# A change to a kernel

A Trainium2 kernel in raw Bass. Each change is traced through the code before it is run; then its result is given, and at the end why.

## The inputs

From the reference program:

~~~python
D_MODEL = 1024
BATCH = 1
SEQ = 1024
DEPTH = 1
DEC_BATCH = 1
DEC_SEQ = 64
PAST_LEN = 2048
CHUNK = 64
Q_BLOCK = 128
MIX_WIDTH = D_MODEL
DIFF_WIDTH = MIX_WIDTH // 2
SB_WIDTH = MIX_WIDTH - DIFF_WIDTH
DIFF_HEADS = 4
DIFF_QK_DIM = 64
DIFF_V_DIM = DIFF_WIDTH // DIFF_HEADS
DIFF_QK_WIDTH = DIFF_HEADS * 2 * DIFF_QK_DIM
SB_HEADS = 8
SB_HEAD_DIM = SB_WIDTH // SB_HEADS
IN_WIDTH = 2 * DIFF_QK_WIDTH + DIFF_WIDTH + 3 * SB_WIDTH
D_FF = -(-8 * D_MODEL // (3 * 256)) * 256
RMS_EPS = 1e-6
NEG_INF = -1e30
kernel_name = 'hymba_diff_stickbreak_stream_step'
_drawn_inputs = setup_inputs
def setup_inputs(seed: int = 0) -> dict:
    key = jax.random.key(seed)
    ks = jax.random.split(key, 20)
    f32 = jnp.float32
    nrm = lambda k, shape, scale: jax.random.normal(k, shape, f32) * scale
    return {
        'x_prompt': nrm(ks[0], (BATCH, SEQ, D_MODEL), 1.0),
        'x_sample': nrm(ks[1], (DEC_BATCH, DEC_SEQ, D_MODEL), 1.0),
        'cache_diff_k': nrm(ks[2], (DEPTH, DEC_BATCH, PAST_LEN, DIFF_HEADS, 2 * DIFF_QK_DIM), 1.0),
        'cache_diff_v': nrm(ks[3], (DEPTH, DEC_BATCH, PAST_LEN, DIFF_HEADS, DIFF_V_DIM), 1.0),
        'cache_sb_k': nrm(ks[4], (DEPTH, DEC_BATCH, PAST_LEN, SB_HEADS, SB_HEAD_DIM), 1.0),
        'cache_sb_v': nrm(ks[5], (DEPTH, DEC_BATCH, PAST_LEN, SB_HEADS, SB_HEAD_DIM), 1.0),
        'norm_attn_g': 1.0 + nrm(ks[6], (DEPTH, D_MODEL), 0.02),
        'w_in': nrm(ks[7], (DEPTH, D_MODEL, IN_WIDTH), D_MODEL ** -0.5),
        'lambda_q1': nrm(ks[8], (DEPTH, DIFF_QK_DIM), 0.1),
        'lambda_k1': nrm(ks[9], (DEPTH, DIFF_QK_DIM), 0.1),
        'lambda_q2': nrm(ks[10], (DEPTH, DIFF_QK_DIM), 0.1),
        'lambda_k2': nrm(ks[11], (DEPTH, DIFF_QK_DIM), 0.1),
        'diff_subln_g': 1.0 + nrm(ks[12], (DEPTH, DIFF_V_DIM), 0.02),
        'w_out': nrm(ks[13], (DEPTH, MIX_WIDTH, D_MODEL), MIX_WIDTH ** -0.5),
        'norm_ffn_g': 1.0 + nrm(ks[14], (DEPTH, D_MODEL), 0.02),
        'w_gate': nrm(ks[15], (DEPTH, D_MODEL, D_FF), D_MODEL ** -0.5),
        'w_up': nrm(ks[16], (DEPTH, D_MODEL, D_FF), D_MODEL ** -0.5),
        'w_down': nrm(ks[17], (DEPTH, D_FF, D_MODEL), D_FF ** -0.5),
        'norm_final_g': 1.0 + nrm(ks[18], (D_MODEL,), 0.02),
    }
def setup_inputs(seed=0):
    import zlib
    import numpy as np
    out = dict(_drawn_inputs(seed))
    spreads = {}
    factors = {'norm_attn_g': 2.734,
     'lambda_k1': 8.0,
     'lambda_q2': 8.0,
     'diff_subln_g': 6.046,
     'norm_ffn_g': 4.566,
     'norm_final_g': 8.402,
     'cache_diff_k': 8.0,
     'cache_diff_v': 8.0}
    for name, (base, spread) in spreads.items():
        noise = np.random.default_rng([zlib.crc32(name.encode()), seed]).standard_normal(out[name].shape)
        drawn = base * np.exp(spread * noise) if base else spread * noise
        out[name] = __import__('jax').numpy.asarray(drawn.astype(out[name].dtype))
    for name, factor in factors.items():
        out[name] = (out[name] * factor).astype(out[name].dtype)
    return out
~~~

## The kernel

This version passes the check below. Parts that the changes do not touch are left out, as marked.

~~~python
import itertools
import math
from contextlib import ExitStack
import concourse.bass as bass
from concourse import mybir
F32 = mybir.dt.float32
F32R = mybir.dt.float32r
ALU = mybir.AluOpType
ACT = mybir.ActivationFunctionType
AX = mybir.AxisListType
P = 128
CHUNK = 64
# ... lines 13 to 15 left out
BANK = 512
# ... lines 17 to 34 left out
def project(nc, t):
    dec, seq = t["dec"], t["seq"]
# ... lines 37 to 41 left out
    HT = seq // 2
    TT = HT // P
# ... lines 44 to 46 left out
    NPROD = 7
    NG = t["w_in"].shape[1] // (2 * BANK)
    M = NPROD * NG
# ... lines 50 to 53 left out
    for _ in range(NG - 1):
# ... lines 55 to 57 left out
    later = [(side, n) for n in range(4, M) for side in "ab"]
# ... lines 59 to 61 left out
    first_unit = [("q", 0), ("q", 1), ("k", 0), ("k", 1)]
    high_order += sum(n_parts[1:], []) + ["both"] + first_parts + later + first_unit
    low_order = [("w", 0), ("w", 1)] + n_parts[0] + [("own", 2), ("own", 3)] + [("w", k) for k in range(2, KD)]
    low_order += sum(n_parts[1:], []) + ["both"] + first_parts + later + first_unit
    sum_order = ["both", ("t1", 0), ("s1", 0), ("s1", 1), ("s1", 2), ("t2", 0), ("s1", 3)]
    sum_order += [("s2", r) for r in range(TT)] + ["s3", ("t3", 0), ("t4", 0), "s4"]
    sum_order += [(kind, g) for g in range(1, NG) for kind in ("t1", "t2", "t3", "t4")]
    copy_order = [("p1", 0, r) for r in range(TT)]
    copy_order += [x for g in range(NG) for x in
                   ([("p1", g, r) for r in range(TT)] if g else []) + [("sample", 2 * g)] +
                   [("p5", g, r) for r in range(TT)] + [("sample", 2 * g + 1)]]
    high, low, sum_of, copy_of = ({what: n + 1 for n, what in enumerate(order_of)}
                                  for order_of in (high_order, low_order, sum_order, copy_order))
    with ExitStack() as ctx:
        def sbuf(name, shape, dtype=F32):
            return ctx.enter_context(nc.sbuf_tensor(name, shape, dtype))
        def psum(name, shape):
            return ctx.enter_context(nc.psum_tensor(name, shape, F32))
        def sem(name):
            return ctx.enter_context(nc.semaphore(name))
        a_raw = sbuf("a_raw", [P, 7, HK, HT])
        a11, a12, a22, s3, s1, s2, s4 = (a_raw[:, j] for j in range(7))
# ... lines 84 to 95 left out
        squares, g_sb = (s4.rearrange("p a n -> p (a n)")[:, j * D:(j + 1) * D] for j in range(2))
        out_sb = t["staging"][:, 0:TT * BANK].rearrange("p (s n) -> p s n", n=BANK)
        ps_proj = psum("ps_proj", [P, NBANK, BANK])
        ps_s = psum("ps_s", [P, 3, BANK])
        x_loaded = [t["x_first_loaded"]] + [sem(f"x_loaded{i}") for i in range(1, 3)]
        w_first_loaded = [sem(f"w_first_loaded{i}") for i in range(4)]
        w_more_loaded = [sem(f"w_more_loaded{i}") for i in range(2)]
        g_loaded = sem("g_loaded")
        squared = sem("squared")
        rstd_done = sem("rstd_done")
        normed = sem("normed")
        turned = sem("turned")
        n_raw = sem("n_raw")
        highs_done = sem("highs_done")
        lows_done = sem("lows_done")
        sums_made = sem("sums_made")
        projected = sem("projected")
        copied = sem("copied")
        added = sem("added")
        summed = sem("summed")
        steps_cleared = sem("steps_cleared")
        steps_loaded, steps_stored = t["steps_loaded"], t["steps_stored"]
        steps_made = sem("steps_made")
# ... lines 119 to 128 stand in the diff
            return x[:, j * BANK:min((j + 1) * BANK, x.shape[1])]
        first_scale = QSCALE / SLOPES[0]
        def slot(n):
            x = t["shared"][:, n % 2 * 4 * HK * BANK:(n % 2 + 1) * 4 * HK * BANK]
            return [x[:, j * HK * BANK:(j + 1) * HK * BANK].rearrange("p (k n) -> p k n", k=HK) for j in range(4)]
        def factors(n):
            g, q = divmod(n, NPROD)
            b11, b21, b12, b22, t2 = (w_raw[:, s] for s in PLACES[g])
            return ((a11, b11), (a12, b21), (s1, b11), (s2, t2), (s3, b12), (a22, b21), (s4, b22))[q]
        def landed(g, b):
            if g:
                return w_first_loaded[b], 16 * (g + 1)
            return w_more_loaded[b - 2], 16
        def result(n, r):
            return 2 * r + n if n < 2 else TT * n + r
        result_of = {result(n, r): (n, r) for n in range(M) for r in range(TT)}
        def bank(n, r):
            return ps_proj[:, result(n, r) % NBANK]
        def done(n, r):
            return result(n, r) + 1
        def adds(n, r, last=True):
            g, q = divmod(n, NPROD)
            ahead, each = {1: (0, 1), 3: (TT, 2), 4: (3 * TT, 2), 5: (5 * TT, 1), 6: (6 * TT, 1)}[q]
            return TT * NPROD * g + ahead + each * r + (each if last else 1)
# ... lines 153 to 161 left out
        @block.sync
        def _(sp):
# ... lines 164 to 169 left out
            def load_w(g, b):
                if g:
                    sp.wait_ge(lows_done, low["b", NPROD * (g - 1) + 2 + b])
# ... lines 173 to 177 left out
            def store_half(c, n, col, upper, s):
                sp.wait_ge(added, adds(n, TT - 1))
# ... lines 180 to 183 left out
            def store_sample(m):
                sp.wait_ge(summed, m + 1)
# ... lines 186 to 199 left out
            def load_first_unit():
                sp.wait_ge(lows_done, low["a", M - 1])
# ... lines 202 to 216 left out
            for g in range(NG):
                more = g + 1 < NG
# ... lines 219 to 232 left out
                if g == 0:
                    sp.wait_ge(lows_done, low["both"])
# ... lines 235 to 246 left out
        @block.gpsimd
# ... lines 248 to 274 left out
        @block.scalar
        def _(act):
# ... lines 277 to 303 left out
            def copy_5(g, r):
                act.wait_ge(projected, done(NPROD * g + 2, r))
                if g:
                    act.wait_ge(added, adds(NPROD * g - 1, r))
# ... lines 308 to 310 left out
            def store(g, upper, r):
                act.wait_ge(added, adds(NPROD * g + (5 if upper else 6), r))
# ... lines 313 to 381 left out
            for n in range(2, M):
# ... lines 383 to 388 left out
                if n == M - 1:
                    nc.scalar.preload_act_table_set("natural_log_exp_and_others")
                    act.wait_ge(g_loaded, 80 + 64)
                    wait_product(act, M - 2)
                    for what in first_unit[0:3]:
                        high_unit(what)
                    store(g, 0, 0)
                    high_unit(first_unit[3])
# ... lines 397 to 400 left out
                if n + 2 < M:
# ... lines 402 to 405 left out
                if q in (5, 6):
                    for r in range(TT - 1 if n == M - 1 else 0, TT):
                        store(g, int(q == 5), r)
        @block.vector
        def _(dve):
# ... lines 411 to 419 left out
            def low_n(p):
                t0, n = rows[p]
                for j in range(2):
# ... lines 423 to 427 left out
                    nc.vector.tensor_tensor(lo, turned_values(p, j), hi.bitcast(F32), ALU.subtract).then_inc(lows_done, 1)
            def low_first(k):
                dve.wait_ge(highs_done, high["w", k])
                _, _, hi, lo = slot(k // HK)
                nc.vector.tensor_tensor(lo[:, k % HK], w_raw[:, k // HK, k % HK], hi[:, k % HK].bitcast(F32),
                                        ALU.subtract).then_inc(lows_done, 1)
# ... lines 434 to 436 left out
            def low_both():
                dve.wait_ge(highs_done, high["both"])
                hi, lo = (s_parts[:, 2 * HK:, a:a + dec] for a in (0, dec))
                nc.vector.tensor_tensor(lo, s_raw[:, 0], hi.bitcast(F32), ALU.subtract).then_inc(lows_done, 1)
# ... lines 441 to 457 left out
            def sum_t(g, k):
                b11, b21, b12, b22, t2 = (w_raw[:, s] for s in PLACES[g])
                if k == 1:
                    dve.wait_ge(lows_done, low["b", NPROD * g] if g else low["w", HK - 1])
                    dve.wait_ge(*landed(g, 2))
                    nc.vector.tensor_tensor(b11, b12, b11, ALU.subtract).then_inc(sums_made, 1)
                elif k == 2:
                    dve.wait_ge(*landed(g, 3))
                    dve.wait_ge(sums_made, sum_of["t1", g])
                    if g:
                        dve.wait_ge(lows_done, low["b", NPROD * g - 1])
# ... lines 469 to 472 left out
                else:
                    dve.wait_ge(sums_made, sum_of["t2", g])
                    dve.wait_ge(lows_done, low["b", NPROD * g + 1] if g else low["w", KD - 1])
                    nc.vector.tensor_tensor(b21, b21, t2, ALU.subtract).then_inc(sums_made, 1)
            def low_a(n, what, cols=slice(None)):
                hi, lo, _, _ = slot(n)
                dve.wait_ge(highs_done, high[what])
                nc.vector.tensor_tensor(lo[:, :, cols], factors(n)[0][:, :, cols], hi[:, :, cols].bitcast(F32),
                                        ALU.subtract).then_inc(lows_done, 1)
            def low_b(n):
                _, _, hi, lo = slot(n)
                dve.wait_ge(highs_done, high["b", n])
                nc.vector.tensor_tensor(lo, factors(n)[1], hi.bitcast(F32), ALU.subtract).then_inc(lows_done, 1)
            def low_sum(n, r):
                low_a(n, (("s1", "s2")[n - 2], r), slice(r * P, (r + 1) * P))
            def add(n, r):
# ... lines 489 to 491 left out
                if q == 1:
# ... lines 493 to 495 left out
                    nc.vector.tensor_tensor(c11[:, r], ps, c12[:, r], ALU.add).then_inc(added, 1)
                elif q == 3:
                    dve.wait_ge(copied, copy_of["p5", g, r])
                    dve.wait_ge(added, adds(NPROD * g + 1, r))
                    nc.vector.tensor_tensor(c12[:, r], ps, c12[:, r], ALU.add).then_inc(added, 1)
                    dve.wait_ge(added, adds(n, r, False))
                    nc.vector.tensor_tensor(c22[:, r], c22[:, r], c12[:, r], ALU.add).then_inc(added, 1)
                elif q == 4:
                    dve.wait_ge(added, adds(n - 1, r))
                    if g:
                        dve.wait_ge(stored[r], 32 * g)
                    nc.vector.tensor_tensor(out_sb[:, r], ps, c12[:, r], ALU.add).then_inc(added, 1)
                    dve.wait_ge(added, adds(n, r, False))
                    nc.vector.tensor_tensor(c12[:, r], ps, c22[:, r], ALU.add).then_inc(added, 1)
                elif q == 5:
                    dve.wait_ge(added, adds(n - 1, r))
                    nc.vector.tensor_tensor(out_sb[:, r], ps, out_sb[:, r], ALU.add).then_inc(added, 1)
                else:
                    dve.wait_ge(added, adds(NPROD * g + 3, r))
                    dve.wait_ge(stored[r], 32 * g + 16)
                    nc.vector.tensor_tensor(out_sb[:, r], ps, c22[:, r], ALU.add).then_inc(added, 1)
            def low_unit(what):
# ... lines 518 to 520 left out
                if kind == "q":
# ... lines 522 to 526 left out
                    nc.vector.scalar_tensor_tensor(lo, x, first_scale, hi, ALU.mult,
                                                   ALU.subtract).then_inc(lows_done, 1)
                else:
                    nc.vector.tensor_tensor(lo, ps_s[:, 2 * j], hi, ALU.subtract).then_inc(lows_done, 1)
            def add_low_rows(m):
                dve.wait_ge(copied, copy_of["sample", m])
                nc.vector.tensor_tensor(s_out[:], sample_bank(m)[dec:2 * dec], s_out[:], ALU.add).then_inc(summed, 1)
# ... lines 534 to 538 left out
            for k in (2, 3):
                nc.vector.tensor_copy(slot(0)[2][:, k], w_raw[:, 0, k]).then_inc(lows_done, 1)
            for k in (2, 3):
                dve.wait_ge(lows_done, low["own", k])
                _, _, hi, lo = slot(0)
                nc.vector.tensor_tensor(lo[:, k], w_raw[:, 0, k], hi[:, k].bitcast(F32),
                                        ALU.subtract).then_inc(lows_done, 1)
# ... lines 546 to 588 left out
            for n in range(2, M):
                g, q = divmod(n, NPROD)
                if n == M - 1:
                    low_unit(first_unit[0])
                    low_unit(first_unit[1])
                if q not in (0, 2):
                    for r in range(TT):
                        add(n, r)
                        if n == M - 1 and r < 2:
                            low_unit(first_unit[2 + r])
                if n > 2 and q in (1, 6):
                    add_low_rows(2 * g + q // 6)
                if n + 2 < M:
# ... lines 602 to 615 left out
        @block.tensor
        def _(pe):
# ... lines 618 to 627 left out
            def turn_unit(j):
                pe.wait_ge(g_loaded, 80 + 64)
                if j:
                    pe.wait_ge(summed, 2 * (NG - 1) + 1)
# ... lines 632 to 645 left out
            def free_bank(n, r):
                if result(n, r) >= NBANK:
# ... lines 648 to 651 left out
                    else:
                        pe.wait_ge(added, adds(old, row, q != 3))
                return bank(n, r)
            def multiply_sample(n):
                g, q = divmod(n, NPROD)
                j, f, first = {0: (0, 0, True), 1: (0, 1, False), 4: (1, 0, True), 6: (1, 2, False)}[q]
                if first and g:
                    pe.wait_ge(summed, 2 * (g - 1) + j + 1)
                elif n == 0:
                    pe.wait_ge(lows_done, low["n", SAMPLE, 1])
                elif n == 4:
                    pe.wait_ge(n_raw, 2 * NT)
                elif n == 6:
                    pe.wait_ge(lows_done, low["both"])
# ... lines 666 to 680 left out
            for r in range(TT):
                for k in range(KD):
# ... lines 683 to 685 left out
                    if k % HK == 0:
                        if r == TT - 1:
                            multiply_sample(n)
                        pe.wait_ge(lows_done, low["n", r, n])
                        res = free_bank(n, r)
                    if r == 0:
                        pe.wait_ge(lows_done, low["w", k])
                    last = passes(n, r, k % HK, res, k % HK == 0)
                    if k % HK == HK - 1:
                        last.then_inc(projected, 1)
            for n in range(2, M):
                g, q = divmod(n, NPROD)
                for r in range(TT):
                    if r == TT - 1 and q in (0, 1, 4, 6):
                        multiply_sample(n)
                    if n in (2, 3):
                        pe.wait_ge(lows_done, low[("s1", "s2")[n - 2], r])
                    if r == 0:
                        pe.wait_ge(lows_done, low["b", n])
                    res = free_bank(n, r)
                    for k in range(HK):
                        if n == 2 and r == 0 and k == 2:
                            turn(8, 0)
                            turn(8, 1)
                        last = passes(n, r, k, res, k == 0)
                    last.then_inc(projected, 1)
                    if n == M - 1 and r < 2:
                        turn_unit(r)
def load_mixed(t, sp, i):
    t0, n = token_tiles(t["seq"], t["dec"])[mix_order(t["seq"])[i]]
    half = t["mixed1"].shape[1]
    landed = t["m_loaded"][i % 2]
    sp.dma_start(t["md"][0:n, i % 2], t["mixed"][t0:t0 + n, 0:half]).then_inc(landed, 16)
    sp.dma_start(t["ms_raw"][:, i % 2, :, 0:n],
                 t["mixedT"].rearrange("(k p) n -> p k n", p=P)[:, :, t0:t0 + n]).then_inc(landed, 16)
    if t0 == t["seq"]:
        sp.dma_start(t["m1"], t["mixed1"][t0:t0 + n, :]).then_inc(landed, 16)
def norm_heads_dve(nc, dve, t, i):
    NT = t["seq"] // P + 1
    n = P if i < NT - 1 else t["dec"]
    NH = t["mixed1"].shape[1] // P
    combined = t["combined"]
    d = t["md"][0:n, i % 2]
    dh = d.rearrange("p (h v) -> p h v", h=NH)
    squares = t["squares_m"][0:n]
    dve.wait_ge(t["m_loaded"][i % 2], 32 * (i // 2 + 1) + (16 if i == NT - 1 else 0))
    if i == NT - 1:
        nc.vector.tensor_tensor(d, t["m1"][0:n], d, ALU.add).then_inc(t["lam_combined"], 1)
        dve.wait_ge(t["lam_combined"], 1)
    if i >= 1:
        dve.wait_ge(combined, 5 * i - 3)
    nc.vector.tensor_tensor(squares, d, d, ALU.mult).then_inc(combined, 1)
    dve.wait_ge(combined, 5 * i + 1)
    nc.vector.tensor_reduce(t["head_sq"][0:n, i % 2], squares.rearrange("p (h v) -> p h v", h=NH),
# ... lines 740 to 758 left out
def attend(nc, t):
    seq, dec, past = t["seq"], t["dec"], t["past"]
    NU, ND, SPU = 8, 4, 5
    NSTEP, SB0 = NU * SPU, ND * SPU
    LIVE = past + dec
    KW = seq + LIVE
    NB = seq // P
    HALF = (NB + 1) * P
    SLOT = 2 * HALF
    VT = NB + -(-LIVE // P)
# ... lines 769 to 786 left out
    def parts(x):
        if is_sample(x):
            return [(NB, 0, LIVE)]
# ... lines 790 to 798 left out
    def blocks(x):
        if is_sample(x):
            return [(0, k // P, 0, k, min(P, LIVE - k)) for k in range(0, LIVE, P)]
# ... lines 802 to 853 left out
        for kind, table in (("prep", prep_at), ("shift", shift_at), ("wout", wout_at)):
# ... lines 855 to 865 left out
    def slot_of(e):
        return t["raw_order"][e % RAW]
    def prep_count(piece):
        return PREPS * piece[0] + piece[1] + 1 - MADE
    def turned_count(piece):
        return (PREPS - 2) * piece[0] + sum(what != "q" for what, _, _, _ in pieces[:piece[1] + 1]) - MADE // 2
    def shift_count(piece):
        return len(SHIFTED) * (piece[0] - ND) + SHIFTED.index(piece[1]) + 1
    def raw_loads(kind, piece):
        if kind == "prep":
            return 2 if pieces[piece[1]][0] == "qk" else 1
        if kind == "shift":
            where, r, _, _ = vpieces[piece[1]]
            return 2 if where == "sample" else 3 if r == 0 else 1
        return 1
    raw_landed = []
    for e, (kind, piece) in enumerate(raw_list):
        raw_landed.append((raw_landed[e - RAW] if e >= RAW else 0) + 16 * raw_loads(kind, piece))
    t["raw_final"] = {slot_of(e): raw_landed[e] for e in range(len(raw_list))}
    with ExitStack() as ctx:
        def sbuf(name, shape, dtype=F32):
            return ctx.enter_context(nc.sbuf_tensor(name, shape, dtype))
        def psum(name, shape):
# ... lines 889 to 894 stand in the diff
        qS_lo = [sbuf(f"qS_lo{b}", [P, P], F32R)[:] for b in range(2)]
        v = [sbuf(f"v{b}", [P, VT, P])[:] for b in range(2)]
        v_last = [sbuf(f"v_last{b}", [P, NB + 1])[:] for b in range(2)]
# ... lines 898 to 908 stand in the diff
        lam_rows = sbuf("lam_rows", [P, 1])
        zero_row = sbuf("zero_row", [1, P])
        ps_z = psum("ps_z", [P, RING, BANK])
        ps_aT = psum("ps_aT", [P, 2, 4, P])
        ps_o = psum("ps_o", [P, 2, BANK])
        raw_loaded = t["raw_loaded"]
        v_near = [sem(f"v_near{b}") for b in range(2)]
        v_far = [sem(f"v_far{b}") for b in range(2)]
        v_last_loaded = [sem(f"v_last_loaded{b}") for b in range(2)]
        wo_hi_done = sem("wo_hi_done")
        wo_lo_done = sem("wo_lo_done")
        lam_dve = t["lam_dve"]
        lam_act = sem("lam_act")
        zeroed = sem("zeroed")
        tables = sem("tables")
        near_done = sem("near_done")
        lowest_scaled = sem("lowest_scaled")
        far_done = sem("far_done")
        stripes = sem("stripes")
        masks = sem("masks")
        prep_turned = sem("prep_turned")
        prep_hi = sem("prep_hi")
        prep_lo = sem("prep_lo")
        scored = sem("scored")
        biased = sem("biased")
        kept = sem("kept")
        weights = sem("weights")
        inverted = sem("inverted")
        ratio_done = sem("ratio_done")
        ready = sem("ready")
        shifted = sem("shifted")
        a_turned = sem("a_turned")
        a_copied = sem("a_copied")
# ... lines 942 to 948 stand in the diff
            return 32 if j < 2 else 80
        @block.sync
        def _(sp):
            def load_raw(e):
                kind, piece = raw_list[e]
                if e == READY:
                    for slot in range(4, 7):
                        sp.wait_ge(t["stored"][slot], t["stored_all"][slot])
                if e < RAW:
                    for slot in t["raw_order"][2:e + 1]:
                        sp.wait_ge(t["stored"][slot], t["stored_all"][slot])
                if e >= RAW:
                    old, gone = raw_list[e - RAW]
                    if old == "prep" and pieces[gone[1]][0] == "q":
                        sp.wait_ge(prep_lo, prep_count(gone))
                    elif old == "prep":
                        sp.wait_ge(prep_turned, turned_count(gone))
                    elif old == "shift":
                        sp.wait_ge(shifted, shift_count(gone))
                    else:
                        sp.wait_ge(wo_lo_done, gone + 1)
                slot, landed = raw[:, slot_of(e)], raw_loaded[slot_of(e)]
                if kind == "wout":
# ... lines 972 to 1054 left out
                    load_raw(loaded)
                    loaded += 1
                if i == FIRST:
                    load_values(0)
                if i % SPU == 1 and 0 < i and (i + 4) // SPU < NU:
                    load_values((i + 4) // SPU)
                if 0 <= i - 2:
                    store(i - 2)
                if i == NSTEP - 3:
                    sp.dma_start(t["subln"][:], t["diff_subln_g"].partition_broadcast(P)) \
                        .then_inc(t["subln_loaded"], 16)
                if NSTEP - 2 <= i < NSTEP:
                    for s in range(4):
                        sp.wait_ge(o_stored[s], 32 * len(range(s, i - 2, 4)))
                    for slot in (i - NSTEP + 2, i - NSTEP + 4):
                        kind, last = raw_list[max(e for e in range(len(raw_list)) if slot_of(e) == slot)]
                        if kind == "wout":
                            sp.wait_ge(wo_lo_done, last + 1)
                        elif kind == "shift":
                            sp.wait_ge(shifted, shift_count(last))
                        else:
                            sp.wait_ge(prep_lo, prep_count(last))
                    load_mixed(t, sp, i - NSTEP + 2)
# ... lines 1078 to 1083 stand in the diff
            for k, a in enumerate(HALVES):
# ... lines 1085 to 1090 stand in the diff
                    nc.gpsimd.memset(off, 0).then_inc(zeroed, 1)
            pool.wait_ge(zeroed, 10)
            def scale_lowest(x):
                pool.wait_ge(tables, 4)
                pool.wait_ge(biased, seg0[x + 1])
                nc.gpsimd.tensor_scalar(lowest[:, x % 4], lowest[:, x % 4], SLOPES[x // SPU], 0.0, ALU.mult,
                                        ALU.add).then_inc(lowest_scaled, 1)
            def make_masks():
                pool.wait_ge(biased, seg0[SB0])
                pool.wait_ge(tables, 4)
                nc.gpsimd.memset(near[:], 0.0).then_inc(stripes, 1)
                pool.wait_ge(stripes, 1)
                nc.gpsimd.affine_select(out=near[:, seq - P:], in_=near[:, seq - P:], compare_op=ALU.is_gt, fill=1.0,
                                        base=0, pattern=[[-1, P]], channel_multiplier=1).then_inc(masks, 1)
                pool.wait_ge(masks, 1)
                nc.gpsimd.memset(far[:], 0.0).then_inc(stripes, 1)
                pool.wait_ge(stripes, 2)
                for k, a in enumerate(HALVES):
                    pool.wait_ge(masks, k + 1)
                    nc.gpsimd.affine_select(out=far[a:a + CHUNK, past:], in_=far[a:a + CHUNK, past:],
                                            compare_op=ALU.is_gt, fill=1.0, base=0, pattern=[[-1, CHUNK]],
                                            channel_multiplier=1).then_inc(masks, 1)
                pool.wait_ge(masks, 3)
# ... lines 1114 to 1117 left out
        @block.scalar
        def _(act):
# ... lines 1120 to 1141 left out
            def exps(x, j):
# ... lines 1143 to 1145 left out
                if is_sample(x):
                    r, h, n, at, low = 0, 0, LIVE, 0, len(units(x)) - 1
                else:
                    r, h = divmod(j, 2)
                    _, off, n = parts(x)[r]
                    at, low = h * HALF + off, 4 * r + 2 * h + len(segments(n)) - 1
                act.wait_ge(lowest_scaled, x + 1)
                nc.scalar.activation(z(x, at, n), z(x, at, n), ACT.Exp, bias=lowest[:, x % 4, low:low + 1],
# ... lines 1154 to 1229 left out
        @block.vector
        def _(dve):
# ... lines 1232 to 1259 left out
            def near_distances():
                dve.wait_ge(tables, 2)
                last = near[:, seq - P:]
                nc.vector.scalar_tensor_tensor(last, last, -1.0, last, ALU.mult, ALU.max).then_inc(near_done, 1)
                dve.wait_ge(near_done, 1)
                nc.vector.memset(near[0:CHUNK, seq - CHUNK:], MASKED).then_inc(near_done, 1)
            def far_distances():
                dve.wait_ge(tables, 4)
                last = far[:, past:]
                nc.vector.scalar_tensor_tensor(last, last, -1.0, last, ALU.mult, ALU.max).then_inc(far_done, 1)
            def read_scores(x, j):
# ... lines 1271 to 1282 left out
                for h in range(banks(x)):
                    s = seg0[x] + banks(x) * j + h
                    if is_sample(x):
                        table, low = far[:, a:a + m], c
                    else:
                        at = seq - n + a
                        table, low = near[:, at:at + m], 4 * r + 2 * h + c
                    start = 3e38
                    if c:
                        dve.wait_ge(biased, s - banks(x) + 1)
                        start = lowest[:, x % 4, low - 1:low]
                    dve.wait_ge(scored, s + 1)
                    nc.vector.tensor_tensor_reduce(z(x, h * HALF + off + a, m), ps_z[:, (e + h) % RING, 0:m], table,
                                                   1.0, start, ALU.add, ALU.min,
                                                   lowest[:, x % 4, low:low + 1]).then_inc(biased, 1)
# ... lines 1298 to 1320 left out
            def survive(x, j):
                if is_sample(x):
                    at, n, mask, segs = 0, LIVE, far[:], seg0[x + 1]
                else:
                    r, h = divmod(j, 2)
                    _, off, n = parts(x)[r]
                    at, mask = h * HALF + off, near[:, seq - n:]
# ... lines 1328 to 1398 left out
        @block.tensor
        def _(pe):
# ... lines 1401 to 1410 left out
                        pe.wait_ge(biased, s)
                    else:
                        pe.wait_ge(kept, s - seg0[SB0])
            def prepare(piece):
                u, j = piece
                what = pieces[j][0]
                if what == "q":
                    return
                e = raw_of["prep", piece]
                bank = bank_of["prep", piece]
                pe.wait_ge(raw_loaded[slot_of(e)], raw_landed[e])
                release(bank)
                ps = ps_z[:, bank % RING]
                n, m = (2, dec) if what == "qk" else (4, P)
                for k in range(n):
                    last = nc.tensor.transpose(ps[:, k * P:k * P + m], raw[0:m, slot_of(e), k], t["ident"][0:m, 0:m])
                last.then_inc(prep_turned, 1)
            def score(x, j):
                u = x // SPU
                r, a, m, c = units(x)[j]
                b = parts(x)[r][0]
                e = bank_of["score", (x, j)]
                if j == 0 and x % SPU == 0 and u:
                    pe.wait_ge(prep_lo, prep_count((u, 3)))
                if j == 0 and is_sample(x):
                    pe.wait_ge(prep_lo, prep_count((u, PREPS - 1)))
                    if u < 2:
                        pe.wait_ge(zeroed, 10)
                m = max(m, WIDE)
                if is_sample(x):
                    release(e)
                    out = ps_z[:, e % RING, 0:m]
                    k_hi, k_lo = kT_hi[u % 2][:, seq + a:seq + a + m], kT_lo[u % 2][:, seq + a:seq + a + m]
                    nc.tensor.matmul(out, qS_hi[u % 2], k_hi, start=True, stop=False)
                    nc.tensor.matmul(out, qS_hi[u % 2], k_lo, start=False, stop=False)
                    nc.tensor.matmul(out, qS_lo[u % 2], k_hi, start=False, stop=True).then_inc(scored, 1)
                    return
                release(e)
                release(e + 1)
                rows = [slice(h, h + CHUNK) for h in HALVES]
                outs = [ps_z[:, (e + h) % RING, 0:m] for h in range(2)]
                q_hi = [qT_hi[u % 2][p, b * P:(b + 1) * P] for p in rows]
                q_lo = [t["even_last"][p] if u % 2 == 0 and b == NB - 1 else qT_lo[u % 2][p, b * P:(b + 1) * P]
                        for p in rows]
                k_hi, k_lo = ([k[u % 2][p, a:a + m] for p in rows] for k in (kT_hi, kT_lo))
                for h in range(2):
                    nc.tensor.matmul(outs[h], q_hi[h], k_hi[h], start=True, stop=False)
                for h in range(2):
                    nc.tensor.matmul(outs[h], q_hi[h], k_lo[h], start=False, stop=False)
                for h in range(2):
                    nc.tensor.matmul(outs[h], q_lo[h], k_hi[h], start=False, stop=True).then_inc(scored, 1)
            def turn(x, g):
# ... lines 1463 to 1477 left out
            def values(G):
# ... lines 1479 to 1484 left out
                            pe.wait_ge(v_near[u % 2], 32 * (u // 2 + 1))
                        if is_sample(x):
                            pe.wait_ge(v_far[u % 2], 80 * (u // 2 + 1))
                    elif x % SPU == 0:
                        pe.wait_ge(shifted, shift_count((u, SHIFTED[1])))
                    elif is_sample(x):
                        pe.wait_ge(shifted, shift_count((u, SHIFTED[2])))
                    if x >= 2:
                        pe.wait_ge(o_done, x - 1)
                for i, (r, k, h, _, m) in enumerate(groups(x)[g]):
                    w = aT[0:m, G % AT, i]
                    n = parts(x)[r][2]
                    first, final = k == 0, (k + 1) * P >= n
                    val = v[u % 2][0:m, (NB if is_sample(x) else 0) + k]
                    out = ps_o[:, x % 2]
                    if is_diff(x):
                        last = nc.tensor.matmul(out[:, r * P:(r + 1) * P], w, val, start=first, stop=final)
                    elif is_sample(x):
                        for a in HALVES:
                            last = nc.tensor.matmul(out[a:a + CHUNK, 0:dec], val[:, a:a + CHUNK], w[:, a:a + CHUNK],
                                                    start=first, stop=final)
                    else:
                        a = h * CHUNK
# ... lines 1508 to 1513 stand in the diff
                    for j in turned_now:
                        turn(i, j)
                    for j in turned_now:
                        if grp0[i] + j >= LAG:
                            values(grp0[i] + j - LAG)
                    for j in slots:
                        if i == NSTEP and j < LAG:
                            values(len(owner) - LAG + j)
                    for j in slots:
                        if 0 <= i + SCORE < NSTEP and j < len(units(i + SCORE)):
                            score(i + SCORE, j)
                    for piece in pieces_of(i, s):
                        prepare(piece)
def halves_of(t0, n, half):
    out = []
    for h in range(2):
        a, b = max(t0, h * half), min(t0 + n, (h + 1) * half)
        if a < b:
            out.append((h, a - h * half, a - t0, b - a))
    return out
def mix(nc, t):
    tiles = [token_tiles(t["seq"], t["dec"])[i] for i in mix_order(t["seq"])]
    NT = len(tiles)
# ... lines 1537 to 1541 left out
    with ExitStack() as ctx:
        def sbuf(name, shape, dtype=F32):
            return ctx.enter_context(nc.sbuf_tensor(name, shape, dtype))
        def psum(name, shape):
            return ctx.enter_context(nc.psum_tensor(name, shape, F32))
        def sem(name):
            return ctx.enter_context(nc.semaphore(name))
# ... lines 1549 to 1583 left out
        TH = t["half"]
# ... lines 1585 to 1588 left out
        block = ctx.enter_context(nc.Block())
        @block.sync
# ... lines 1591 to 1612 left out
        @block.gpsimd
# ... lines 1614 to 1627 left out
        @block.scalar
# ... lines 1629 to 1673 left out
        @block.vector
# ... lines 1675 to 1755 left out
        @block.tensor
# ... lines 1757 to 1847 left out
def feed(nc, t):
    seq, dec = t["seq"], t["dec"]
# ... lines 1850 to 1854 left out
    TH = t["half"]
    near = seq - TH
# ... lines 1857 to 1859 left out
    NU = NF
    NPROD = 7
    M = NPROD * NU
# ... lines 1863 to 1865 left out
    HT = seq // 2
    TT = HT // P
    GROUPS = [range(k, min(k + 4, NP)) for k in range(0, NP, 4)]
    NG = len(GROUPS)
# ... lines 1870 to 1876 left out
    def steps_until(q, k):
        return (q * NG + k // 4 + 1) * TT
    def summed(name, q, r):
        return TT * sum(name in names for names in TAKEN_BY[:q]) + r + 1
    def step_of(q, r):
        return (q * NG + NG - 1) * TT + r + 1
    def last_group(q):
        return entry_of[q, GROUPS[-1][0]]
    with ExitStack() as ctx:
        def sbuf(name, shape, dtype=F32):
            return ctx.enter_context(nc.sbuf_tensor(name, shape, dtype))
        def psum(name, shape):
            return ctx.enter_context(nc.psum_tensor(name, shape, F32))
        def sem(name):
            return ctx.enter_context(nc.semaphore(name))
# ... lines 1892 to 1978 left out
        sample_summed = sem("sample_summed")
# ... lines 1980 to 1994 left out
        block = ctx.enter_context(nc.Block())
# ... lines 1996 to 2008 left out
        @block.sync
        def _(sp):
# ... lines 2011 to 2038 left out
            def load_entry(e):
# ... lines 2040 to 2046 left out
                elif e == 3:
                    sp.wait_ge(w_lo_done, M)
# ... lines 2049 to 2053 left out
                a_raw, b_raw = raw(e)
# ... lines 2055 to 2057 left out
                sp.dma_start(a_raw, t["s_dram"][A_PLACE[q], k]).then_inc(landed, 16)
# ... lines 2059 to 2099 left out
            sp.wait_ge(w_lo_done, M)
# ... lines 2101 to 2121 left out
        @block.gpsimd
        def _(pool):
            for m in range(2, M):
# ... lines 2125 to 2145 left out
        @block.scalar
        def _(act):
# ... lines 2148 to 2159 left out
            def split_n(k):
                src = (spare, raw_n[0][0], raw_n[0][1], raw_n[1][0], raw_n[1][1])[k - 2]
                cols = slice(near if k == 2 else 0, TH)
# ... lines 2163 to 2183 left out
            def high_sample():
                act.wait_ge(sample_loaded, 16)
                nc.scalar.copy(sample[:, 0:NF, 0:dec], sample_raw).then_inc(sample_hi_done, 1)
                act.wait_ge(sample_summed, 1)
                nc.scalar.copy(sample[:, NF:, 0:dec], sample_sum).then_inc(sample_hi_done, 1)
            def square(c):
# ... lines 2190 to 2192 left out
                if i < NT - 1:
                    for name, q in (("y12", 5), ("y11", 2)) if i < TT else (("y21", NPROD - 1), ("y22", 5)):
                        act.wait_ge(corners[name], summed(name, q, i % TT))
# ... lines 2196 to 2200 left out
            for n in range(M):
# ... lines 2202 to 2206 left out
                if n + RING - 2 < M:
# ... lines 2208 to 2219 left out
        @block.vector
        def _(dve):
            def sum_n(k):
                rest = slice(near, TH)
# ... lines 2224 to 2240 left out
            def split_n(k):
                src = (spare, raw_n[0][0], raw_n[0][1], raw_n[1][0], raw_n[1][1])[k - 2]
                cols = slice(near if k == 2 else 0, TH)
# ... lines 2244 to 2329 left out
            def add_even_odd():
# ... lines 2331 to 2333 left out
                nc.vector.tensor_tensor(sample_sum, pairs[:, :, 0], pairs[:, :, 1], ALU.add).then_inc(sample_summed, 1)
# ... lines 2335 to 2339 left out
            def add_result(q, r):
# ... lines 2341 to 2346 left out
                for name in TAKEN_BY[q]:
                    if summed(name, q, r) > TT:
                        dve.wait_ge(corners[name], summed(name, q, r) - TT)
# ... lines 2350 to 2432 left out
        @block.tensor
        def _(pe):
# ... lines 2435 to 2453 left out
            def free_bank(n):
# ... lines 2455 to 2460 left out
                else:
                    q, r = divmod(n - NBANK, TT)
                    last = TAKEN_BY[q][-1]
                    pe.wait_ge(corners[last], summed(last, q, r))
# ... lines 2465 to 2496 left out
            for q in range(NPROD):
                for g in range(NG):
# ... lines 2499 to 2506 left out
def encoder_step(nc, t):
    D = t["x_prompt"].shape[1]
    tiles = token_tiles(t["seq"], t["dec"])
    T = t["seq"] + t["dec"]
    with (
        nc.sbuf_tensor("ident", [P, P], F32) as ident,
        nc.sbuf_tensor("neg_half", [P, 4], F32) as neg_half,
        nc.sbuf_tensor("lam", [P, 8], F32) as lam,
        nc.semaphore("lam_dve") as lam_dve,
        nc.sbuf_tensor("staging", [P, 3 * D], F32) as staging,
        nc.sbuf_tensor("shared", [P, 2 * D * D // P], F32R) as shared,
        nc.semaphore("m_loaded0") as m_loaded0,
        nc.semaphore("m_loaded1") as m_loaded1,
        nc.semaphore("pair_loaded0") as pair_loaded0,
        nc.semaphore("pair_loaded1") as pair_loaded1,
        nc.semaphore("parts_split_hi") as n_hi,
        nc.semaphore("parts_split_lo") as n_lo,
        nc.semaphore("part_sums") as sums,
        nc.sbuf_tensor("subln", [P, P], F32) as subln,
        nc.sbuf_tensor("head_stats", [P, 3, 2, t["mixed1"].shape[1] // P], F32) as head_stats,
        ExitStack() as ctx,
    ):
        stored = [ctx.enter_context(nc.semaphore(f"stored{i}")) for i in range(7)]
        raw_loaded = [ctx.enter_context(nc.semaphore(f"raw_loaded{i}")) for i in range(6)]
        o_stored = [ctx.enter_context(nc.semaphore(f"o_stored{i}")) for i in range(4)]
        t.update(lam_dve=lam_dve)
        t.update(ident=ident, neg_half=neg_half, lam=lam, staging=staging, shared=shared)
# ... lines 2534 to 2536 left out
        for name in ("subln_loaded", "subln_scaled", "lam_combined", "combined", "head_rstd_done", "w_sums",
                     "w_hi_done", "w_lo_done", "multiplied"):
            t[name] = ctx.enter_context(nc.semaphore(f"shared_{name}"))
# ... lines 2540 to 2547 left out
        t["y_stored"] = ctx.enter_context(nc.semaphore("y_stored"))
        for name in ("steps_loaded", "steps_stored"):
            t[name] = ctx.enter_context(nc.semaphore(name))
        t["h_stored"] = [ctx.enter_context(nc.semaphore(f"h_stored{i}")) for i in range(3)]
# ... lines 2552 to 2563 left out
                          for i in range(2)]
        t["raw_order"] = [4, 5, 0, 1, 2, 3]
        upper = D * D // P
        t["wo_hi"], t["wo_lo"] = ([shared[:, a + (k % (D // P // 2)) * D + (0 if k < D // P // 2 else upper):][:, 0:D]
                                   for k in range(D // P)] for a in (0, D * D // P // 2))
        KW = t["seq"] + t["past"] + t["dec"]
        ends = list(itertools.accumulate((upper, KW, KW, t["seq"], t["seq"] - P)))
        assert ends[-1] <= shared.shape[1]
        t["even_k"] = [shared[:, a:a + KW] for a in ends[0:2]]
        t["even_q"] = [shared[:, a:b] for a, b in zip(ends[2:4], ends[3:5])]
        cleared = ctx.enter_context(nc.semaphore("cleared"))
        t["x_first_loaded"] = ctx.enter_context(nc.semaphore("x_first_loaded"))
        with nc.Block() as block:
            @block.sync
            def _(sp):
                sp.dma_start(staging[:, 0:D], t["x_prompt"][0:P, :]).then_inc(t["x_first_loaded"], 16)
            @block.gpsimd
            def _(pool):
                nc.gpsimd.memset(ident[:], 0.0).then_inc(cleared, 1)
                nc.gpsimd.memset(neg_half[:], -0.5).then_inc(cleared, 1)
                pool.wait_ge(cleared, 2)
                nc.gpsimd.affine_select(out=ident[:], in_=ident[:], compare_op=ALU.not_equal, fill=1.0, base=0,
                                        pattern=[[-1, P]], channel_multiplier=1).then_inc(cleared, 1)
                pool.wait_ge(cleared, 3)
# ... lines 2588 to 2595 stand in the diff
            nc.sbuf_tensor("blocks", [P, 5 * WIDTH], F32) as blocks,
            nc.sbuf_tensor("parts_early", [P, 6 * WIDTH], F32R) as parts_early,
            nc.psum_tensor("ps_feed", [P, 4, 2, BANK], F32) as ps,
        ):
            t["ps"] = ps
            def block_of(i):
                return blocks[:, i * WIDTH:(i + 1) * WIDTH].rearrange("p (k n) -> p k n", k=HK)
            t["raw_n"] = [[block_of(3), block_of(4)], [block_of(0), block_of(1)]]
            t["spare"], t["blocks"], t["half"] = block_of(2), blocks, TH
            areas = [parts_early[:, i * 2 * WIDTH:(i + 1) * 2 * WIDTH] for i in range(3)]
            areas += [shared[:, i * 2 * WIDTH:(i + 1) * 2 * WIDTH] for i in range(3)]
            t["areas"] = areas
            t["part_hi"], t["part_lo"] = ([x[:, s * WIDTH:(s + 1) * WIDTH].rearrange("p (k n) -> p k n", k=HK)
                                           for x in areas] for s in range(2))
            t["pair_raw"] = [staging[:, 0:2 * D].rearrange("p (k n) -> p k n", k=D // P),
                             blocks[:, 2 * WIDTH:2 * WIDTH + 2 * D].rearrange("p (k n) -> p k n", k=D // P)]
            t["s1"], t["s2"] = (staging[:, 2 * D + a * HK * P:2 * D + (a + 1) * HK * P]
                                .rearrange("p (k n) -> p k n", k=HK) for a in range(2))
            at = 6 * WIDTH + 2 * HK * P
            t["ring_first"] = [None, [shared[:, at + a * HK * P:at + (a + 1) * HK * P]
                                      .rearrange("p (k n) -> p k n", k=HK) for a in range(2)]]
            mix(nc, t)
            feed(nc, t)
_INS = ['x_prompt', 'x_sample', 'cache_diff_k', 'cache_diff_v', 'cache_sb_k', 'cache_sb_v', 'norm_attn_g', 'w_in',
# ... lines 2620 to 2629 left out
    seq, dec, past, D = xp.shape[1], xs.shape[1], ck.shape[2], xp.shape[2]
# ... lines 2631 to 2654 left out
        for kind in "kv":
# ... lines 2656 to 2672 left out
~~~

## The check

Each version is built for the chip and then run in the instruction-level simulator with its race detector on. The run must end, and the outputs must be finite and agree with the reference within bounds. A version can fail by a data race, a semaphore race, a deadlock, NaN or inf, wrong values, a read of memory that it has not written, or a refusal by the build. The simulator fills memory that was never written with NaN and refuses most reads of bytes that still belong to an earlier tile. The race detector takes semaphore waits and drains, with what follows from them, as order. Queue order serves between TensorE's matmuls and transposes, except in the row-tile case below; on another engine it does not order a compute instruction's write after an earlier compute instruction's read, whatever the distance. It also counts as data races, when nothing orders them, two engines on one PSUM bank and 32-partition quadrant, reads included; two matmuls from different row tiles of one tiling mode into one bank and quadrant; and two Pool instructions in which different Q7 cores both read or both write the same 16 partitions, the cores being counted from each operand's start partition. A wait on an engine's compute instruction covers its earlier compute instructions. Most reads of SBUF or PSUM bytes last written under another tensor's name are refused, padding included.

## Change 1, to the kernel above

~~~diff
--- before.py
+++ after.py
@@ -119,10 +119,13 @@
         stored = t["stored"]
         early = s_raw[:].rearrange("p a k n -> p (a k n)")[:, 0:6 * CHUNK].rearrange("p (j n) -> p j n", n=CHUNK)
         lambdas, lam_prod = early[:, 0:4], early[:, 4:6]
-        block = ctx.enter_context(nc.Block())
+        t["unit_split"] = lows_done, low[first_unit[-1]]
+        t["factors_split"] = lows_done, low["a", M - 1]
+        t["sample_summed"] = summed, 2 * NG
+        block = t["block"]
         def first_raw(what):
             kind, j = what
-            return a_raw[:, 2 * j + (kind == "k"), 0]
+            return a_raw[:, 3 + 2 * j + (kind == "k"), 0]
         def first_half(parts, what):
             kind, j = what
             x = t["even_" + kind][parts]
@@ -889,6 +892,9 @@
             return ctx.enter_context(nc.psum_tensor(name, shape, F32))
         def sem(name):
             return ctx.enter_context(nc.semaphore(name))
+        near = sbuf("near", [P, seq])
+        far = sbuf("far", [P, LIVE])
+        lowest = sbuf("lowest", [P, 4, 8])
         kT_hi, kT_lo = ([t["even_k"][a], sbuf(name, [P, KW], F32R)[:]] for a, name in enumerate(("kT_hi", "kT_lo")))
         qT_hi, qT_lo = ([t["even_q"][a], sbuf(name, [P, seq], F32R)[:]] for a, name in enumerate(("qT_hi", "qT_lo")))
         qS_hi = [sbuf(f"qS_hi{b}", [P, P], F32R)[:] for b in range(2)]
@@ -898,11 +904,8 @@
         raw = t["staging"][:].rearrange("p (s i n) -> p s i n", s=RAW, n=P)
         lam = t["lam"]
         z_arena = sbuf("z", [P, ZS, SLOT])
-        near = sbuf("near", [P, seq])
-        far = sbuf("far", [P, LIVE])
         aT = sbuf("aT", [P, AT, 4, P])
         o_sb = sbuf("o_sb", [P, 4, 2 * P])
-        lowest = sbuf("lowest", [P, 4, 8])
         row_sum = sbuf("row_sum", [P, 4, 2, 2])
         inv_sum = sbuf("inv_sum", [P, 4, 2, 2])
         ratio = sbuf("ratio", [P, 4, 2])
@@ -942,7 +945,7 @@
         a_used = sem("a_used")
         o_done = sem("o_done")
         o_stored = t["o_stored"]
-        block = ctx.enter_context(nc.Block())
+        block = t["block"]
         def z(x, at, n):
             return z_arena[:, x % ZS, at:at + n]
         def shift_stage(j):
@@ -1078,6 +1081,7 @@
             store(NSTEP - 1, 0)
         @block.gpsimd
         def _(pool):
+            pool.wait_ge(*t["factors_split"])
             nc.gpsimd.memset(lowest[:], 0.0).then_inc(tables, 1)
             nc.gpsimd.iota(near[:], [[-1, seq]], base=seq - P, channel_multiplier=1,
                            allow_small_or_imprecise_dtypes=True).then_inc(tables, 1)
@@ -1085,6 +1089,7 @@
                 pool.wait_ge(tables, k + 2)
                 nc.gpsimd.iota(far[a:a + CHUNK], [[-1, LIVE]], base=past, channel_multiplier=1,
                                allow_small_or_imprecise_dtypes=True).then_inc(tables, 1)
+            pool.wait_ge(*t["sample_summed"])
             for q in qS_hi + qS_lo:
                 for a in HALVES:
                     off = q[a:a + CHUNK, CHUNK - a:P - a].bitcast(mybir.dt.uint32)
@@ -1508,6 +1513,7 @@
                         last = nc.tensor.matmul(out[a:a + CHUNK, r * P:(r + 1) * P], val[:, a:a + CHUNK], w,
                                                 start=first, stop=final)
                 last.then_inc(a_used, 1)
+            pe.wait_ge(*t["unit_split"])
             for i in iterations:
                 for s, slots in enumerate(SLICES):
                     turned_now = [j for j in slots if 0 <= i < NSTEP and j < len(groups(i))]
@@ -2588,8 +2594,10 @@
         with nc.sbuf_tensor("s_out", [t["dec"], BANK], F32) as s_out, \
                 nc.sbuf_tensor("even_last", [P, P], F32R) as even_last:
             t["s_out"], t["even_last"] = s_out, even_last
-            project(nc, t)
-            attend(nc, t)
+            with nc.Block() as block:
+                t["block"] = block
+                project(nc, t)
+                attend(nc, t)
         TH, HK = T // 2, D // P // 2
         WIDTH = HK * TH
         with (
~~~

### Trace

1. Hunks, in order.
 - `project`: three (semaphore, value) pairs go into `t`: `unit_split` and `factors_split` on `lows_done`, `sample_summed` on `summed`. The function's own Block becomes `t["block"]`. `first_raw` moves from `a_raw` planes 0..3 to planes 3..6.
 - `attend`: `near`, `far`, `lowest` are allocated first, so `kT_hi` through `z_arena` move up. Tensors after `far` keep their place until `lowest`'s old position is passed.
 - `attend`: its own Block becomes `t["block"]`.
 - Pool: waits on `factors_split` before `lowest`/`near`/`far`, and on `sample_summed` before the `qS` memsets.
 - PE: waits on `unit_split` before `iterations`.
 - `encoder_step`: one Block surrounds both functions.

2. Constants. IN_WIDTH = 1024 + 512 + 1536 = 3072, so NG = 3, M = 21 and M-1 = 20 (q = 6). HT = 512, TT = 4, HK = 4. One `a_raw` plane is 4*512*4 = 8192 bytes, so `a_raw` is 57344 bytes. `ps_s` has three banks and PSUM has eight, so `NBANK` is at most 5.

3. Is the new `first_raw` safe? The planes are a11, a12, a22, s3, s1, s2, s4. `load_first_unit` waits for `low["a", M - 1]`, the low split of s4 for product 20. Every earlier split of s1, s2 and s3 comes before it on VectorE, and each `low_a` first waits for its ScalarE high split. Planes 3..6 are therefore free at that load. It closes with `sp.wait_ge(lows_done, low["a", M - 1])`.

4. Where do the Pool tables land? If the freed space is handed out from the same base, `near` is 4096 bytes, `far` 2112*4 = 8448 and `lowest` 128, together 12672. That lies in a11 (0..8191) and a12 (8192..16383). Their last factor readers are products 14 and 15, before `low["a", 20]`. The unit's raw data now starts at plane 3, byte 24576, so the tables do not touch it. The old planes 0..3 would have clashed. Closed by `pool.wait_ge(*t["factors_split"])`.

5. `qS` memsets. After 12672 come two 12544-byte k tensors and two 4096-byte q tensors, so `qS` spans 45952..47999. That is plane 5, beyond its raw piece at 40960..43007. `summed` reaches 6 only in `add_low_rows(5)`, which follows VectorE's low units and adds of n = 20. The memsets come after every split of s2. This closes.

6. `v` starts at 48000 with VT = 8 + 17 = 25, 12800 bytes each, and covers the last raw piece at 49152..51199. `turn_unit(1)` reads that piece. The SP queue must pass project's sample stores first. If the last is `store_sample(5)`, it waits for `summed` 6, which lies after `low_unit(first_unit[3])` and hence after the transpose. The SP loop body is left out, so this is likely closed but not proved.

7. `z` moves up by 12672 bytes less nothing in between, over the area where `near` and `far` stood. VectorE writes it after waiting for `scored`, and PE follows its own earlier reads in project. DMA reads of the result halves `c11` and `c12` end at `stored[4]` and `stored[5]`. The waits for those in `attend` belong to SP, as before, and the exact placement of the halves is left out. No new finding can be drawn.

8. PSUM. In the old code the end of the first Block separated project's bank readers from attend's PE writes. What separates them now? PE waits only for `low[first_unit[-1]]`. In VectorE's loop for n = 20 the order is `add(20,0)`, `low_unit(first_unit[2])`, `add(20,1)`, `low_unit(first_unit[3])`, then `add(20,2)`, `add(20,3)`, `add_low_rows(5)`. So `unit_split` covers the adds for r = 0 and 1 only.

9. Banks of those adds: `result(20, r)` = 80 + r. With NBANK = 5 the rows sit in banks 0, 1, 2, 3 of `ps_proj`. In `attend`, `ps_aT` takes two banks and `ps_o` two, leaving RING at most 4 for `ps_z`, allocated first. So `ps_z` with RING = 4 takes banks 0..3.

10. First PE writes in `attend`. `score(0, 0)` has u = 0, so it skips the `prep_lo` wait. It releases `e` and `e + 1` and writes two banks. If it starts the ring, these are 0 and 1, whose readers are covered. The next `score(0, 1)` takes banks 2 and 3. VectorE may still be reading 2 in `nc.vector.tensor_tensor(out_sb[:, r], ps, c22[:, r], ALU.add)` for r = 2, and 3 for r = 3.

11. Could something else order it? `release` waits for `biased` or `kept` of an earlier ring user, and the first round has none. `prepare` waits for `raw_loaded`, which would bring in the waits that SP had passed before that load, if a non-q piece is prepared before the second pair of banks. The tables `SLICES` and `pieces_of` are left out. The four made pieces (two q, two k) serve unit 0's prompt scores directly, so scores can begin without any preparation. The PSUM page of the Trainium skill (PSUM — Partial Sum Buffer) says a TensorE write and a VectorE read in one bank and quadrant at once collide, and the check counts that as a race.

12. Semaphores. `lows_done` and `summed` come from project's ExitStack, which closes before `attend` allocates its own. The printed wait is on a semaphore out of its scope, while others that cross functions (`stored`, `raw_loaded`, `o_stored`) are made in `encoder_step`. If a freed number is given out again inside the same Block, two phases count on one semaphore. Whether numbers return at once, or are cleared at release, is builder behaviour that no line shows. The Trainium skill does not say.

13. Remaining: the even halves lie in `shared` from element 8192. Product 20 uses the lower half and product 19 the upper, and `wait_product(act, M - 2)` guards the writes. PE then reads them behind `unit_split`. This closes. No SBUF growth arises, since the three tables only change position.

14. Weighing. The SBUF moves are well guarded. The weak place is the PE hand-over: the lost Block boundary covered `add(20,2)` and `add(20,3)`, and the replacing wait stops before both. The forecast is a PSUM data race on bank 2 or 3 between the early scores and those adds. Second comes a semaphore fault from `lows_done` and `summed` outliving their scope. It passes if a wait that follows `add(20,2)` and `add(20,3)` falls before the third `ps_z` bank and the semaphore numbers stay distinct.

Verdict before the run: it fails with a data race (chance of passing: 40 in 100).

### Result

The version failed with a data race.

~~~text
PsumBankConflict: PSUM bank conflict (core 0): PE WRITE(ps_z) and the earlier DVE READ(ps_proj) both use PSUM bank 2, partitions 0-31, and nothing orders them: the earlier instruction is DVE instruction #194 and engine PE is only synchronized with DVE instructions through #193.
Prior Instruction I-1196 : DVE TensorTensor wait:S[stored2]>=80 out=[dt.float32@staging_set+1024:[[3072, 128], [1, 512]]] in=[dt.float32@ps_proj_set+1024:[[2560, 128], [1, 512]], dt.float32@c_sb_set+5120:[[6144, 128], [1, 512]]] op=AluOpType.add  update:S[added]++1
Current Instruction I-5118 :  PE Matmult out=[dt.float32@ps_z_set+1024:[[2048, 128], [1, 512]]] in=[dt.float32r@shared_set+8704:[[16384, 64], [1, 512]], dt.float32r@shared_set+15360:[[16384, 64], [1, 128]]] start_tensor_calc=True stop_tensor_calc=False tile_size=(64, 128) tile_position=(0, 0) 
~~~

## Trying a fix

Steps 8 to 10 found it: PE WRITE(ps_z) in bank 2, I-5118, meets DVE READ(ps_proj) I-1196, `add(20, 2)`, DVE #194; `unit_split` reaches only #193. `summed` at 6 follows all four adds and every unit split, so PE needs that one.

~~~diff
--- before.py
+++ after.py
@@ -120,5 +120,4 @@
         early = s_raw[:].rearrange("p a k n -> p (a k n)")[:, 0:6 * CHUNK].rearrange("p (j n) -> p j n", n=CHUNK)
         lambdas, lam_prod = early[:, 0:4], early[:, 4:6]
-        t["unit_split"] = lows_done, low[first_unit[-1]]
         t["factors_split"] = lows_done, low["a", M - 1]
         t["sample_summed"] = summed, 2 * NG
@@ -1514,5 +1513,5 @@
                                                 start=first, stop=final)
                 last.then_inc(a_used, 1)
-            pe.wait_ge(*t["unit_split"])
+            pe.wait_ge(*t["sample_summed"])
             for i in iterations:
                 for s, slots in enumerate(SLICES):
~~~

The sixth `summed` increment comes from `add_low_rows(5)`, behind the adds in banks 2 and 3, the unit splits and the last sample copy, so PE inherits all of them. Nothing in `project` waits for `attend`, so no cycle arises. The remaining risks are semaphores used past their scope and an SBUF overlap resting on left-out placements that this first race may have hidden. They leave passing likelier than not. Chance of passing: 70 in 100.

The patched version passed the check.

The run confirms that waiting for `summed` at 6 removes the race; the patched version was not run on a chip. The patch cures the fault but orders more than needed: `score(0, 0)` now also waits for `add(20, 2)`, `add(20, 3)` and the last sample rows, which gives up an overlap. "PE needs that one" is false for this race: `added` at 84 also follows all four adds and both last unit splits.

## Why change 1 failed

The rule is in the check and on the PSUM page of the Trainium skill, which reports an error and wrong reads for a TensorE write against a VectorE read in one bank and quadrant. Before the change, the end of the Block that `project` made for itself stood between these two. A chip would be exposed too: the add also waits for a store, so PE could overwrite the sums first (not run).

The trace in hindsight. The forecast was right, and steps 8 to 10 decided it. Step 1 is false where it says "Tensors after `far` keep their place until `lowest`'s old position is passed": `aT` and `o_sb` move up by 128 bytes, the size of `lowest`, and only what follows the old `lowest` keeps its place.

The result settles step 9's inference (row lengths 2560 and 2048 give 5 and 4 banks) and step 11's doubt, since no preparation ordered PE first. Step 12's doubt rested on unseen allocation; the patched version still waits on the out-of-scope `lows_done` and `summed` and passes, so the check has no objection. Steps 6 and 7 rested partly on left-out lines; the pass shows no fault there.

To carry over. When two phases are merged into one Block, list, for every PSUM bank that the second phase reuses, the last read or write by each other engine in the first phase, and test that a wait, direct or through other engines, puts it before the second phase's first access to that bank; a wait on an instruction issued midway through the final adds covers only the banks already read.
